# A change to a kernel

A Trainium2 kernel in raw Bass. Each change is traced through the code before it is run; then its result is given, and at the end why.

## The inputs

From the reference program:

~~~python
D_MODEL = 1024
BATCH = 1
SEQ = 512
DEPTH = 2
GRID_W = 64
CTX_LEN = 256
N_MIXERS = 4
HEAD_DIM = 64
ATTN_SCALE = HEAD_DIM ** -0.5
ROPE_THETA = 10000.0
NORM_EPS = 1e-6
Q_BLOCK = 128
N_MOD = 6
DA_HEADS = D_MODEL // (2 * HEAD_DIM)
NA_HEADS = D_MODEL // HEAD_DIM
NA_ROWS_MAX = 8
NA_COLS = 16
LRU_WIDTH = D_MODEL
LRU_BLOCK = 256
LRU_BLOCKS = LRU_WIDTH // LRU_BLOCK
LRU_CONV = 4
LRU_C = 8.0
GQA_Q_HEADS = D_MODEL // HEAD_DIM
GQA_KV_HEADS = GQA_Q_HEADS // 4
D_FF = 4 * D_MODEL
N_MIXERS_2 = 2
N_ATT_LAYERS = (DEPTH + 1) // 2
N_SSM_LAYERS = DEPTH // 2
ATT_HEADS = 16
ATT_KV_HEADS = 4
ATT_GROUP = ATT_HEADS // ATT_KV_HEADS
ATT_DIM = ATT_HEADS * HEAD_DIM
ATT_IN_DIM = ATT_DIM + 2 * ATT_KV_HEADS * HEAD_DIM
WINDOW = 128
BLOCK = 128
SPAN = BLOCK + 2 * WINDOW
ROPE_BASE = 10000.0
ROPE_AXIS_DIM = HEAD_DIM // 2
SSM_D_INNER = 2 * D_MODEL
SSM_HEAD_DIM = 64
SSM_HEADS = SSM_D_INNER // SSM_HEAD_DIM
SSM_GROUPS = 4
SSM_GROUP_HEADS = SSM_HEADS // SSM_GROUPS
def setup_inputs(seed=0):
    out = dict(first_inputs(seed))
    for name, value in second_inputs(seed + 1).items():
        if name != "x":
            out[name + "_2"] = value
    return out
def setup_inputs(seed=0):
    import zlib
    import numpy as np
    out = dict(_drawn_inputs(seed))
    spreads = {}
    factors = {'norm1_g': 8.0,
     'norm2_g': 4.361,
     'a_q_norm_g': 8.0,
     'a_k_norm_g': 8.0,
     'a_lambda_q1': 8.0,
     'a_lambda_k1': 8.0,
     'a_lambda_q2': 8.0,
     'a_lambda_k2': 8.0,
     'a_subln_g': 8.0,
     'b_q_norm_g': 8.0,
     'b_k_norm_g': 8.0,
     'b_rpb': 54.398,
     'ctx_2': 6.304,
     'c_ctx_2': 3.811,
     'b_mod_2': 3.087,
     'att_sink_2': 8.0,
     'ssm_conv_b_2': 8.0,
     'ssm_d_2': 8.0,
     'ssm_norm_g_2': 33.51}
    for name, (base, spread) in spreads.items():
        noise = np.random.default_rng([zlib.crc32(name.encode()), seed]).standard_normal(out[name].shape)
        drawn = base * np.exp(spread * noise) if base else spread * noise
        out[name] = jnp.asarray(drawn.astype(out[name].dtype))
    for name, factor in factors.items():
        out[name] = (out[name] * factor).astype(out[name].dtype)
    return out
~~~

## The kernel

This version passes the check below. Parts that the changes do not touch are left out, as marked.

~~~python
from contextlib import ExitStack, contextmanager
import numpy as np
import concourse.bass as bass
from concourse import mybir
P = 128
D = 1024
KD = D // P
LAT_TILES, CTX_TILES = 4, 2
TOK_TILES = LAT_TILES + CTX_TILES
N_LAT, N_CTX = LAT_TILES * P, CTX_TILES * P
N_TOK = N_LAT + N_CTX
GRID_W = 64
HEAD_DIM = 64
PAIRS = D // (2 * HEAD_DIM)
SLAB_K, SLAB_N = 4, 512
# ... lines 16 to 19 left out
ALPHA = (2.0 * 2) ** 0.25
NORM_EPS = 1e-6
LN_EPS = 1e-5
NEG = -1e30
EXP = "exp_and_others"
WINDOW_COLS = 16
N_ROWS = N_LAT // GRID_W
KV_HEADS = 4
# ... lines 28 to 42 left out
class Chain:
    def __init__(self, eng, sem, start=0):
        self.eng, self.sem, self.start, self.k = eng, sem, start, 0
    def __call__(self, ins):
        self.k += 1
        ins.then_inc(self.sem.h, 1)
        self.eng.wait_ge(self.sem.h, self.sem.n + self.start + self.k)
# ... lines 50 to 53 left out
        self.count, self.half = count, half
def columns_stream(w, n_slabs, col0=0):
    rows = w.rearrange("(k p) n -> p k n", p=P)
    return Stream(n_slabs, lambda n, h: rows[:, h * SLAB_K:(h + 1) * SLAB_K, ds(col0 + n * SLAB_N, SLAB_N)])
def rows_stream(w):
    rows = w.rearrange("(k p) n -> p k n", p=P)
# ... lines 60 to 71 left out
def load_half(K, sp, g, h, src, first=False):
# ... lines 73 to 83 left out
def stream_loads(K, sp, stage, load_mod=None):
# ... lines 85 to 112 left out
def engines(K):
    if K.shared is not None:
        yield K.shared
    else:
        with K.nc.Block() as block:
            yield block
# ... lines 119 to 121 left out
        K.shared = block
        yield
        K.shared = None
        K.feed = None
# ... lines 126 to 152 left out
    def __init__(self, K, src, k_tiles, classes, gate, pairs=None, scan=None):
# ... lines 154 to 161 left out
    def evacuated(self, K, pe, k, c=None):
# ... lines 163 to 179 left out
    def __init__(self, K, kind, tiles, out, rows=None, junk=None):
        self.kind, self.tiles, self.out = kind, tiles, out
        self.rows, self.loaded = rows, K.small_loaded.n
# ... lines 183 to 202 left out
        link = Chain(dve, K.dve_chain)
# ... lines 204 to 244 left out
        link = Chain(act, K.act_chain)
# ... lines 246 to 262 left out
        def _(sp):
            sp.wait_ge(*behind)
            for out, src in pairs:
                sp.dma_start(out, src.partition_broadcast(P)).then_inc(K.small_loaded.h, 16)
# ... lines 267 to 269 left out
        self.src, self.tiles, self.gain, self.bias = src, tiles, gain, bias
# ... lines 271 to 285 left out
    feed, K.feed = K.feed, None
# ... lines 287 to 292 left out
    def __init__(self, K, stream, next_stream, chunked=False, unrolled=False):
# ... lines 294 to 296 left out
        self.last, self.before_turns = next_stream is None, False
# ... lines 298 to 313 left out
def gemm_stage(K, stream, nxt, k_tiles, tiles, evacuate, evac_on, hi_t=None, lo_t=None, hold=False, norm=None, affine=None, behind=None, turning=None,
               before_turns=False):
# ... lines 316 to 335 left out
        part = n % per if unrolled else 0
# ... lines 337 to 367 left out
        part = n % per if unrolled else per - 1
# ... lines 369 to 382 left out
        def _(sp):
            stream_loads(K, sp, st)
        @block.scalar
        def _(act):
            def body(n, ahead):
                if ahead:
                    split_hi(K, act, st.g0 + n + 1, 0)
                reads(act, n, "act")
                if ahead and not (hold and n == held):
                    split_hi(K, act, st.g0 + n + 1, 1)
            ahead_loop(act, st, body)
# ... lines 394 to 412 left out
            def _(pool):
                turning.pool_swaps(K, pool)
        if evac_on == "dve":
            @block.gpsimd
            def _(pool):
                blocks = stream.count // per
                pool.wait_ge(K.small_loaded.h, K.small_loaded.n)
                pool.wait_ge(K.gained.h, K.gained.n)
                with pool.Fori(0, blocks) as n:
                    for j, t in enumerate(tiles):
                        residual_add(K, pool, K.scaled.n + nt * n + j, t, n, j)
        @block.tensor
        def _(pe):
            if unrolled:
                for n in range(stream.count):
                    pe_body(n, None)
            else:
                with pe.Fori(0, stream.count) as n:
                    pe_body(n, None)
    K.held = st.g0 + stream.count if hold else None
# ... lines 433 to 445 left out
def mlp_stage(K, stream, nxt, tiles, mod=None, hold=False, norm=None):
# ... lines 447 to 495 left out
        def _(sp):
            stream_loads(K, sp, st, load_mod if mod else None)
# ... lines 498 to 568 left out
        def _(pool):
            pool.wait_ge(K.gained.h, K.gained.n)
            with pool.Fori(0, chunks) as c:
                for h in range(2):
                    for j, t in enumerate(tiles):
                        residual_add(K, pool, sc0 + 2 * nt * c + h * nt + j, t, h, j)
# ... lines 575 to 655 left out
    K.held = st.g0 + 2 * chunks if hold and not st.last else None
# ... lines 657 to 671 left out
def operand_stage(K, src, k_tiles, ctx, dst_hi, dst_lo, scale=None, bias=None, norm=None, affine=None, feat=None, gate=None, gate_scale=1.0,
                  loads=(), feeds=True, by_pairs=False, late=None, scan=None, by_columns=False):
# ... lines 674 to 676 left out
    tiles = TOK_TILES if ctx else LAT_TILES
    cols = tiles * P
    feat = feat or K.feat
    held, K.held = K.held, None
# ... lines 681 to 707 left out
            def _(sp):
                sp.wait_ge(K.added.h, K.scaled.n)
                if scan is not None:
                    scan.sp_regions(sp)
                for out, src in loads:
                    sp.dma_start(out, src).then_inc(K.small_loaded.h, 16)
                sp.wait_ge(K.small_loaded.h, sm0 + 16 * len(loads))
        @block.vector
        def _(dve):
            if norm is not None:
                norm.rest(K, dve)
            lo_parts(dve)
# ... lines 720 to 780 left out
        K.feed = Feed(fl0, operand=operand) if late is None else LateFeed(fl0, operand, late, K.scale_done.n)
class Modulation:
    def __init__(self, layer, w, first=0):
        self.layer, self.w, self.first = layer, w.rearrange("(k p) n -> p k n", p=P), first
# ... lines 785 to 793 left out
        mm = pe.transpose(out[:, b * P:(b + 1) * P], rows[:, b * P:(b + 1) * P], K.ident[:, :])
# ... lines 795 to 816 left out
    def turns(self, K, pe, part):
        for i in range(2):
            pe.wait_ge(K.row_out.h, self.ro0 + 2 * part + i + 1)
            mod_turns(K, pe, self.bank(K, part, i), K.first_rows[part][:, i, :], 4).then_inc(K.mod_turned.h, 1)
    def sums(self, K, dve, part):
        link = Chain(dve, K.dve_chain)
# ... lines 823 to 865 left out
    blocks = 4
    rows = w_mod.rearrange("(k p) n -> p k n", p=P)
# ... lines 868 to 975 left out
    K.held = 0
# ... lines 977 to 980 left out
        mm = pe.matmul(K.bank[6 - 2 * cls + k // 4][:, (k % 4) * P:(k % 4 + 1) * P],
                       K.modT[:, part * KD + k, cls:cls + 1].to_broadcast([P, P]), K.ident[:, :], start=True, stop=True)
    mm.then_inc(K.mm_done.h, 1)
def gate_evacuations(K, act, mm0, classes, scale=1.0):
# ... lines 985 to 989 left out
def scale_stage(K, part, gain_at=None, bias_at=None):
# ... lines 991 to 1041 left out
def heads_gemm_stage(K, stream, nxt, parts, gains, rope=None, bias=False):
# ... lines 1043 to 1046 left out
    loads = 2 + (2 if rope else 0)
# ... lines 1048 to 1214 left out
    K.held = st.g0 + stream.count
# ... lines 1216 to 1249 left out
    def __init__(self, pair, tile, keys, masks=None, unrotated=()):
        self.pair, self.tile, self.keys, self.masks, self.unrotated = pair, tile, keys, masks or {}, unrotated
        self.nk = len(keys)
        self.at = (0, self.nk)
    def span(self, m):
        return slice(self.at[m] * P, (self.at[m] + self.nk) * P)
    def segments(self):
        runs = []
        for i, kt in enumerate(self.keys):
# ... lines 1259 to 1264 left out
        blocks = range(heads * self.nk)
# ... lines 1266 to 1282 left out
        ins = pool.tensor_tensor(g[:, m], g[:, m], K.window_mask[:, :, :], ALU.add)
    ins.then_inc(K.g_ready.h, 1)
def turn_stage(K, items, loads=(), rounded=(), copies=(), bias=False, turned_first=None):
    sm0, st0, sr0, sg0 = K.small_loaded.n, K.src_turned.n, [s.n for s in K.src_read], K.staged.n
    copied = len(items) - len(copies)
    (g_held, K.held), used = (K.held, None), 2 * K.slabs
    ev0, ro0, pc0 = K.evacuated.n, K.rotated.n, K.pool_chain.n
    bank = lambda i: K.bank[(i - len(items)) % 8]
    blocks = lambda i, part: bank(i).rearrange("p (a b) -> p a b", a=4)[:, :, part]
# ... lines 1292 to 1295 left out
            def _(sp):
                load_half(K, sp, *K.last_load)
# ... lines 1298 to 1312 left out
            def _(pool):
                pool.wait_ge(K.evacuated.h, ev0)
                pool.wait_ge(K.rotated.h, ro0)
                for dst, src in copies:
                    pool.tensor_copy(dst, src).then_inc(K.staged.h, 1)
        if bias:
            @block.gpsimd
            def _(pool):
                pool.wait_ge(K.small_loaded.h, sm0 + 16 * len(loads))
                for p in range(3):
                    pool.memset(bias_of(K, p)[:, :, 1, :], 0.0)
                for p in range(3):
                    mask_bias(K, pool, p)
# ... lines 1326 to 1368 left out
def attention_stage(K, units, q_of, k_of, values, out, diff=False, sink=False, mod=None, squares=False):
# ... lines 1370 to 1373 left out
    p_mat, pT_mat = (K.p_mat_diff, K.pT_mat_diff) if diff else (K.p_mat, K.pT_mat)
    chunks = [u.chunks(heads) for u in units]
    base = {s: s.n for s in (K.s_done, K.s_read, K.nm_done, K.p_done, K.inv_done, K.w_done, K.o_done, K.o_read,
                             *K.pt_done, *K.pt_read, K.mod_used, K.row_out, K.mod_turned, K.mod_summed)}
    at = lambda s, k: base[s] + k + 1
    ml0, sq0 = K.mod_loaded[0].n, K.sq_done.n
    S = [K.psum[:, 2 * m:2 * m + 2, :].rearrange("p a b -> p (a b)") for m in range(2)]
    TB = [K.bank[4 + c] for c in range(2 if diff else 3)]
    OB, MB = (K.bank[6], K.bank[7]) if diff else (K.bank[7], None)
# ... lines 1383 to 1389 left out
    turned = [K.src_read[e].n for e in range(2)]
    with engines(K) as block:
# ... lines 1392 to 1483 left out
        def _(act):
            def copied(v):
                act.wait_ge(K.o_done.h, at(K.o_done, v - 2))
                for c, blocks in enumerate(chunks[v]):
                    act.wait_ge(K.pt_done[c].h, at(K.pt_done[c], order[v, c]))
                    n = len(blocks) * P
                    act.activation(pT_mat[:, v % 2, c * 4 * P:c * 4 * P + n], TB[c][:, 0:n], ACT.Copy).then_inc(K.pt_read[c].h, 1)
            def probabilities(v):
# ... lines 1492 to 1496 left out
                for m in range(2):
# ... lines 1498 to 1500 left out
                    act.activation(p, p, ACT.Exp, bias=K.neg_max[:, v % 4, m:m + 1],
                                   scale=-1.0, accum_out=K.p_sum[:, v % 4, m:m + 1]).then_inc(K.p_done.h, 1)
# ... lines 1503 to 1524 left out
        def _(dve):
            link = Chain(dve, K.dve_chain)
            def minima(v):
# ... lines 1528 to 1537 left out
                if sink:
                    dve.wait_ge(K.s_read.h, at(K.s_read, 2 * v + 1))
                    pair = slice(2 * u.pair, 2 * u.pair + 2)
# ... lines 1541 to 1543 left out
            def inverse_sums(v):
                dve.wait_ge(K.p_done.h, at(K.p_done, 2 * v + 1))
                if sink:
                    link(dve.tensor_tensor(K.p_sum[:, v % 4, :], K.p_sum[:, v % 4, :], K.sink_exp[:, v % 4, :], ALU.add))
                if diff:
                    dve.wait_ge(K.o_read.h, at(K.o_read, v - 4))
                dve.reciprocal(K.p_inv[:, v % 4, :], K.p_sum[:, v % 4, :]).then_inc(K.inv_done.h, 1)
# ... lines 1551 to 1557 left out
            def finish(v):
# ... lines 1559 to 1602 left out
def window_attention_stage(K, context):
    nc = K.nc
    batches = [(p, (2 * i, 2 * i + 1)) for p in range(PAIRS) for i in range(LAT_TILES // 2)]
    NB = len(batches)
    base = {s: s.n for s in (K.s_done, K.s_read, K.p_done, K.inv_done, K.o_done, K.o_read, K.g_ready, K.pt_done[0], K.pt_read[0])}
    upto = lambda s, count: (s.h, base[s] + count)
    bank_of = lambda i, m: K.bank[2 * i + m]
    turning = lambda c: K.bank[4 + c % 3]
    OB = K.bank[7]
    LOCAL = 2 * P
    def keys_of(t):
        return (4, 5, 0, 3) if t == 0 else (t - 1, t, 4, 5)
    turned = [K.src_read[e].n for e in range(2)]
    with engines(K) as block:
        @block.sync
        def _(sp):
            sp.wait_ge(*upto(K.s_read, 2 * LAT_TILES))
            sp.dma_start(*context).then_inc(K.ctx_loaded.h, 16)
            for p in range(3, PAIRS):
                sp.wait_ge(*upto(K.s_read, 2 * LAT_TILES * (p - 1)))
                load_bias(K, sp, p)
        @block.gpsimd
        def _(pool):
            for p in range(3, PAIRS):
                mask_bias(K, pool, p)
        @block.tensor
        def _(pe):
            def scores(b):
                p, tiles = batches[b]
                for i, t in enumerate(tiles):
                    v = 2 * b + i
                    keys = keys_of(t)
                    for half in range(2):
                        first, second = keys[2 * half:2 * half + 2]
                        for m in range(2):
                            rows = slice(m * HEAD_DIM, (m + 1) * HEAD_DIM)
                            if half == 0:
                                pe.wait_ge(*upto(K.s_read, 2 * (v - 2) + m + 1))
# ... lines 1641 to 1643 left out
                    mm.then_inc(K.s_done.h, 1)
            def turns(b):
                for i in range(2):
                    pe.wait_ge(*upto(K.p_done, 2 * (2 * b + i) + 2))
                    for m in range(2):
                        c = 4 * b + 2 * i + m
                        pe.wait_ge(*upto(K.pt_read[0], c - 2))
                        for n in range(4):
                            mm = pe.transpose(turning(c)[:, n * P:(n + 1) * P], K.p_win[:, b % 2, i, m, n * P:(n + 1) * P], K.ident[:, :])
                        mm.then_inc(K.pt_done[0].h, 1)
            def weighted(b):
                p, tiles = batches[b]
                pe.wait_ge(*upto(K.pt_read[0], 4 * b + 4))
                pe.wait_ge(*upto(K.o_read, b))
# ... lines 1658 to 1663 left out
                pe.wait_ge(*upto(K.inv_done, b + 1))
# ... lines 1665 to 1668 left out
                mm.then_inc(K.o_done.h, 1)
            for e in range(2):
                pe.wait_ge(K.src_read[e].h, turned[e])
# ... lines 1672 to 1679 left out
            pe.wait_ge(*upto(K.o_read, NB))
        @block.scalar
        def _(act):
            def probabilities(b):
                for i in range(2):
                    for m in range(2):
                        act.wait_ge(*upto(K.s_read, 2 * (2 * b + i) + m + 1))
                        p = K.p_win[:, b % 2, i, m, :]
                        act.activation(p, p, ACT.Exp, bias=K.win_min[:, b % 2, i, m:m + 1], scale=-1.0,
                                       accum_out=K.win_sum[:, b % 3, i, m:m + 1]).then_inc(K.p_done.h, 1)
            def copied(b):
                act.wait_ge(*upto(K.o_done, b - 1))
                for i in range(2):
                    for m in range(2):
                        c = 4 * b + 2 * i + m
                        act.wait_ge(*upto(K.pt_done[0], c + 1))
                        act.activation(K.pT_win[:, b % 2, i, m, :], turning(c)[:, :], ACT.Copy).then_inc(K.pt_read[0].h, 1)
            act.preload_act_table_set(EXP)
            for s in range(-1, NB):
                if s >= 0:
                    copied(s)
                if s + 1 < NB:
                    probabilities(s + 1)
        @block.vector
        def _(dve):
            link = Chain(dve, K.dve_chain)
            def minima(b):
                p, tiles = batches[b]
                for i, t in enumerate(tiles):
                    dve.wait_ge(*upto(K.s_done, 2 * b + i + 1))
                    if b >= 2:
                        dve.wait_ge(*upto(K.pt_done[0], 4 * (b - 2) + 2 * i + 2))
                    if t == 0:
                        dve.wait_ge(*upto(K.g_ready, p + 1))
                    for m in range(2):
                        g = bias_of(K, p)[:, m].rearrange("p a x -> p (a x)")[:, LOCAL * (t == 0):LOCAL * (t == 0) + 2 * LOCAL]
                        dve.tensor_tensor_reduce(K.p_win[:, b % 2, i, m, :], bank_of(i, m)[:, :], g, 1.0, 3e38, ALU.add, ALU.min,
                                                 K.win_min[:, b % 2, i, m:m + 1]).then_inc(K.s_read.h, 1)
            def inverse_sums(b):
                dve.wait_ge(*upto(K.p_done, 4 * b + 4))
                dve.wait_ge(*upto(K.o_done, b - 1))
                dve.reciprocal(K.win_inv[:, b % 2, :, :], K.win_sum[:, b % 3, :, :]).then_inc(K.inv_done.h, 1)
            def finish(b):
                p, tiles = batches[b]
                dve.wait_ge(*upto(K.o_done, b + 1))
                link(dve.tensor_copy(K.win_rows[:, :], OB[:, LOCAL:2 * LOCAL]))
                out = K.qkv[:, tiles[0]:tiles[1] + 1, p * P:(p + 1) * P]
                as_tiles = lambda ap: ap.rearrange("p (t q) -> p t q", q=P)
                dve.tensor_tensor(out, as_tiles(OB[:, 0:LOCAL]), as_tiles(K.win_rows[:, :]), ALU.mult).then_inc(K.o_read.h, 1)
            for s in range(-2, NB):
                if s >= 1:
                    inverse_sums(s - 1)
                if s + 2 < NB:
                    minima(s + 2)
                if s >= 1:
                    finish(s - 1)
            inverse_sums(NB - 1)
            finish(NB - 1)
            K.dve_chain.n += link.k
    for s, count in ((K.s_done, 2), (K.s_read, 4), (K.p_done, 4), (K.inv_done, 1), (K.o_done, 1), (K.o_read, 1), (K.pt_done[0], 4),
                     (K.pt_read[0], 4)):
# ... lines 1741 to 1746 stand in the diff
    def feature(self, K, pe, kk, j, nt):
        if j == 0:
            pe.wait_ge(K.feat_lo.h, self.lo + kk + 1)
    def ready(self, K, pe, kk, k, j):
        if j == 0:
            pe.wait_ge(K.feat_lo.h, self.lo + kk + k + 1)
def window_split_stage(K, gate):
# ... lines 1754 to 1762 left out
    with engines(K) as block:
        @block.scalar
        def _(act):
            act.wait_ge(K.o_read.h, K.o_read.n)
            for k in range(KD):
                for src, at in pieces(k):
                    ins = act.activation(at(grid(K.hT_hi, k)), src, ACT.Copy)
                ins.then_inc(K.feat_hi.h, 1)
            gate_evacuations(K, act, mm0, 1)
        @block.vector
        def _(dve):
            for k in range(KD):
                dve.wait_ge(K.feat_hi.h, fh0 + k + 1)
                for src, at in pieces(k):
                    ins = dve.tensor_tensor(at(grid(K.hT_lo, k)), src, at(grid(K.hT_hi, k)).bitcast(F32), ALU.subtract)
                ins.then_inc(K.feat_lo.h, 1)
        @block.tensor
        def _(pe):
            gate_rows(K, pe, gate, 0)
# ... lines 1782 to 1785 left out
    K.feed = SplitFeed(fl0)
def split_stage(K, src, tiles, gate, gate_scale=1.0):
    fh0, fl0, mm0 = K.feat_hi.n, K.feat_lo.n, K.mm_done.n
    classes = 2 if tiles > LAT_TILES else 1
    part = lambda ap, t: ap[:, :, t * P:(t + 1) * P]
    source = lambda t: src[:, t, 0:D].rearrange("p (k c) -> p k c", c=P)
    with engines(K) as block:
        @block.scalar
        def _(act):
            act.wait_ge(K.o_read.h, K.o_read.n)
            for t in range(tiles):
                act.activation(part(K.hT_hi, t), source(t), ACT.Copy).then_inc(K.feat_hi.h, 1)
            gate_evacuations(K, act, mm0, classes, gate_scale)
        @block.vector
        def _(dve):
            for t in range(tiles):
                dve.wait_ge(K.feat_hi.h, fh0 + t + 1)
                dve.tensor_tensor(part(K.hT_lo, t), source(t), part(K.hT_hi, t).bitcast(F32), ALU.subtract)\
                   .then_inc(K.feat_lo.h, 1)
        @block.tensor
        def _(pe):
            for cls in range(classes):
                gate_rows(K, pe, gate, cls)
# ... lines 1809 to 1812 left out
    K.feed = Feed(fl0, (K.gate_done.h, K.gate_done.n))
# ... lines 1814 to 1816 left out
        def _(act):
            norm.roots(K, act)
        @block.vector
        def _(dve):
            norm.rest(K, dve)
        @block.sync
        def _(sp):
            for j, t in enumerate(norm.tiles):
                sp.wait_ge(K.normed.h, norm.nr0 + j + 1)
                sp.dma_start(out[t * P:(t + 1) * P, :], norm.out[:, t, :]).then_inc(K.stored.h, 16)
            sp.wait_ge(K.stored.h, K.stored.n + 16 * norm.n)
# ... lines 1828 to 1849 left out
        def _(sp):
            sp.wait_ge(K.added.h, K.scaled.n)
            for out, src in pairs:
                sp.dma_start(out, src).then_inc(K.small_loaded.h, 16)
    K.small_loaded.n += 16 * len(pairs)
class Steps:
# ... lines 1856 to 1863 left out
    def pe_columns(self, K, pe):
        pe.wait_ge(K.feat_done.h, K.feat_done.n)
        pe.transpose(K.bank[6][:, 0:TAPS * 24], K.conv_rows[0:TAPS * 24, :], K.ident[0:TAPS * 24, 0:TAPS * 24])
        pe.transpose(K.bank[7][:, 0:48], K.vec_rows[0:48, :], K.ident[0:48, 0:48]).then_inc(K.turned.h, 1)
# ... lines 1868 to 1881 left out
    def act_columns(self, K, act):
        act.wait_ge(K.turned.h, self.tr0 + 1)
# ... lines 1884 to 1894 left out
        act.activation(e, e, ACT.Exp, scale=-1.0).then_inc(K.act_chain.h, 1)
        act.wait_ge(K.act_chain.h, self.ac0 + 3)
        act.activation(e, e, ACT.Ln, bias=K.one[:, 0:1]).then_inc(K.act_chain.h, 1)
# ... lines 1898 to 1939 left out
        def _(sp):
            sp.wait_ge(K.normed.h, nr)
            sp.dma_start(K.x_dram.rearrange("(t p) n -> p t n", p=P), K.x[:, 0:LAT_TILES, :]).then_inc(K.x_stored.h, 16)
            stream_loads(K, sp, st)
        @block.gpsimd
        def _(pool):
            steps.pool_negative(K, pool)
# ... lines 1947 to 2090 left out
        self.g, self.d, self.tile, self.slot, self.first = group, direction, tile, slot, first
SLOTS = 2 * LAT_TILES
# ... lines 2093 to 2112 left out
        def _(sp):
            sp.wait_ge(K.conv_done.h, K.conv_done.n)
            sp.wait_ge(K.silu_done.h, K.silu_done.n)
            sp.wait_ge(K.back_done.h, K.back_done.n)
            for out, src in ((K.d_skip[:, :], d_skip.partition_broadcast(P)), (K.tri[:, :, :], K.c_tri), (K.ones[:, :], K.c_ones),
                             (K.order_mask[:, :, :], K.c_order_mask), (K.scan_sel[:, :, :], K.c_scan_sel)):
                sp.dma_start(out, src).then_inc(K.small_loaded.h, 16)
# ... lines 2120 to 2124 left out
def scan_stage(K):
# ... lines 2126 to 2130 left out
    base = {s: s.n for s in (K.small_loaded, K.scan_staged, K.cs_done, K.cs_read, K.decay_done, K.dts_done, K.turned, K.b_read,
                             K.cb_done, K.cb_read, K.bd_done, K.bc_done, K.l_done, K.m_done, K.yd_done, K.yd_read, K.yo_done,
                             K.y_read, K.y_added, K.y_whole, K.xd_done, K.st_done, K.state_done, K.xdts_done, K.ln_done, K.y_done, K.ss_done,
                             K.std_done, K.rstd_done, K.scaled_act, K.scaled_dve)}
    z0 = [s.n for s in K.z_tile]
    upto = lambda s, count: (s.h, base[s] + count)
# ... lines 2137 to 2140 left out
    at = lambda d, t, g: d * TOK_TILES * H32 + t * H32 + g * GH
# ... lines 2142 to 2160 left out
        act.activation(cols(t, g), cols(t, g), ACT.Copy, scale=K.y_rstd[:, p:p + 1]).then_inc(K.scaled_act.h, 1)
# ... lines 2162 to 2201 left out
    with engines(K) as block:
        @block.sync
        def _(sp):
            for j in range(LAT_TILES):
                sp.wait_ge(K.z_stored[j].h, K.z_stored[j].n)
            for p in range(G * LAT_TILES):
                g, t = tile_at(p)
                if g:
                    sp.wait_ge(*upto(K.ss_done, p - LAT_TILES + 1))
                sp.dma_start(K.z_g[:, t, :], K.z_dram[t * P:(t + 1) * P, g * GROUP_W:(g + 1) * GROUP_W]).then_inc(K.z_tile[t].h, 16)
# ... lines 2212 to 2405 left out
        def _(dve):
# ... lines 2407 to 2435 left out
            def finish(p):
                gated_by_z(dve, p)
# ... lines 2438 to 2458 left out
            turned = K.psum[:, 0:2, :].rearrange("p b (x d l) -> p (b x) d l", d=2, l=P)
# ... lines 2460 to 2462 left out
            for d in range(2):
                low = slice(64 * d + 32, 64 * d + 64)
# ... lines 2465 to 2478 left out
            for s in range(N):
# ... lines 2480 to 2498 left out
                if s + 2 == N:
                    first = (G - 1) * LAT_TILES
                    dve.wait_ge(*upto(K.std_done, 1))
                    dve.reciprocal(K.y_rstd[:, 0:first], K.y_std[:, 0:first]).then_inc(K.rstd_done.h, 1)
# ... lines 2503 to 2519 left out
        def _(sp):
            for out, src in pairs:
                sp.dma_start(out, src).then_inc(K.small_loaded.h, 16)
            sp.wait_ge(K.small_loaded.h, sm0 + 16 * len(pairs))
# ... lines 2524 to 2528 left out
def program(nc, A, out):
# ... lines 2530 to 2532 left out
    with ExitStack() as ctx:
        def place(name, shape, offset, dtype=F32):
            return nc.alloc_sbuf_tensor_at(name, shape, dtype, offset=offset)
        top = -(-nc.sbuf_base // 32) * 32
        end = nc.sbuf_usable_end
        class Cursor:
            def __init__(self, at, end=end):
                self.at, self.end = at, end
            def put(self, name, shape, dtype=F32):
                tensor = place(name, shape, self.at, dtype)
                self.at += -(-4 * int(np.prod(shape[1:])) // 32) * 32
                assert self.at <= self.end, (name, self.at, self.end)
                return tensor
# ... lines 2546 to 2551 left out
        tile_bytes = TOK_TILES * D * 4
        H = region(2 * tile_bytes)
# ... lines 2554 to 2619 left out
        K.mod_row_wide = place("mod_row_wide", [P, 6 * P], c.at)
        K.mod_acc = c.put("mod_acc", [P, 2, 6 * P])
        K.lam_in = place("lam_in", [P, 4, HEAD_DIM], H + 20 * 1024)
        K.qkv = place("qkv", [P, TOK_TILES, 3 * D], R)
        c = Cursor(qkv_end, R + R_BYTES)
        K.head_gain = c.put("head_gain", [P, 2, HEAD_DIM])
        K.rope_cos = c.put("rope_cos", [P, LAT_TILES, HEAD_DIM])
        K.rope_sin = c.put("rope_sin", [P, LAT_TILES, HEAD_DIM])
# ... lines 2628 to 2635 stand in the diff
        c = Cursor(H)
        K.p_mat_diff = c.put("p_mat_diff", [P, 4, 2 * N_TOK])
        K.pT_mat_diff = c.put("pT_mat_diff", [P, 2, N_TOK])
# ... lines 2639 to 2648 stand in the diff
        K.G = [w.put(f"G{k}", [P, 2, 3, 2 * P]) for k in range(2)]
        K.win_rows = w.put("win_rows", [P, 2 * P])
        K.win_min = w.put("win_min", [P, 2, 2, 2])
        K.win_sum = w.put("win_sum", [P, 3, 2, 2])
# ... lines 2653 to 2665 stand in the diff
        c = Cursor(tables_at, R + R_BYTES)
        K.cos_axes = place("cos_axes", [P, LAT_TILES, HEAD_DIM], qkv_end + 8 * 1024)
        K.sin_axes = place("sin_axes", [P, LAT_TILES, HEAD_DIM], qkv_end + 9 * 1024)
        K.swap_c = place("swap_c", [P, 2, SLAB_N], R + 56 * 1024)
        K.slab_sq = c.put("slab_sq", [P, 2, SLAB_N])
        K.slab_swap = c.put("slab_swap", [P, 2, SLAB_N])
        c = Cursor(R, R + R_BYTES)
        K.qkv2 = c.put("qkv2", [P, TOK_TILES, 3 * SLAB_N])
# ... lines 2674 to 2733 left out
        K.psum = ctx.enter_context(nc.psum_tensor("psum", [P, 8, 512], F32))
        K.bank = [K.psum[:, b, :] for b in range(8)]
        K.x_dram = nc.dram_tensor("x_rest", [N_LAT, D], F32).ap()
# ... lines 2737 to 2740 left out
        def sem(name, credit=CREDIT):
            s = Sem(ctx.enter_context(nc.semaphore(name)), credit)
            if credit:
                K.credited.append(s)
            return s
# ... lines 2746 to 2763 left out
        K.turned = sem("turned")
# ... lines 2765 to 2777 left out
        K.dve_chain = sem("dve_chain")
# ... lines 2779 to 2790 left out
        K.rotated = sem("rotated")
        K.staged = sem("staged")
        K.rounded = sem("rounded")
        K.src_turned = sem("src_turned")
        K.src_read = [sem(f"src_read{e}") for e in range(2)]
        K.b_read = sem("b_read")
        K.s_done = sem("s_done")
        K.s_read = sem("s_read")
# ... lines 2799 to 2804 stand in the diff
        K.o_read = sem("o_read")
        K.rel_loaded = sem("rel_loaded", 0)
        K.g_loaded = [sem(f"g_loaded{b}", 0) for b in range(2)]
        K.g_ready = sem("g_ready")
# ... lines 2809 to 2842 left out
        K.pt_read = [sem(f"pt_read{b}") for b in range(3)]
# ... lines 2844 to 2858 left out
        def modulated(first_shift):
            return dict(scale=lambda k, cls: K.mod_scale[:, k, cls:cls + 1],
                        bias=lambda k, cls: K.modT[:, first_shift * KD + k, cls:cls + 1])
# ... lines 2862 to 2890 left out
        def queries_between_keys():
            items = [turned_between(t, h * 4 * P) if h < 2 else turned_in_place(K.qkv, t, h * 4 * P, 1.0) for h in (0, 2, 1, 3)
                     for t in (latent if h < 2 else every)]
            first = list(range(1, len(items) + 1))
# ... lines 2895 to 2906 left out
        with together(K):
# ... lines 2908 to 2919 left out
            mixed = [4, 0, 1, 5, 2, 3]
# ... lines 2921 to 2947 left out
            operand_stage(K, x_at, KD, True, K.hT_hi, K.hT_lo, **modulated(0))
            early_loads(K, ((K.cos_axes[:, :, :], A["const_cos_axes"]), (K.sin_axes[:, :, :], A["const_sin_axes"])))
            K.rope_cos, K.rope_sin = K.cos_axes, K.sin_axes
            gemm_stage(K, **next_streams(), k_tiles=KD, tiles=every, evacuate=to(K.qkv2), evac_on="act",
                       turning=Turning(K, (SLAB_N, SLAB_N, KV_HEADS * HEAD_DIM)), hold=True, before_turns=True)
# ... lines 2953 to 2970 stand in the diff
            norm = Norm(K, "layer", every, K.xhat)
            gemm_stage(K, **next_streams(), k_tiles=KD, tiles=every, evacuate=gated, evac_on="dve", hold=True, norm=norm)
            scale_stage(K, 4, MIX_GAIN_AT, MIX_BIAS_AT)
            operand_stage(K, xhat_at, KD, True, K.hT_hi, K.hT_lo, **normalised(), norm=norm, gate=5, gate_scale=1 / ALPHA,
# ... lines 2975 to 2990 left out
        with together(K):
            scan_stage(K)
            operand_stage(K, lambda t, k: K.x_tok[:, t, k * P:(k + 1) * P], 16, False, K.yT_hi, K.yT_lo, scan=K.scan_end,
                          scale=lambda k, cls: K.vec_cols[:, 32 + k:33 + k], feat=K.y_feat, gate=2, gate_scale=1 / ALPHA,
                          loads=[(K.x[:, 0:LAT_TILES, :], K.x_dram.rearrange("(t p) n -> p t n", p=P))])
# ... lines 2996 to 3008 left out
def constants():
# ... lines 3010 to 3016 left out
    c["cos_pairs"] = lay(np.repeat(np.cos(ang), 2, axis=-1))
    c["sin_pairs"] = lay(np.stack([-np.sin(ang), np.sin(ang)], axis=-1).reshape(N_LAT, HEAD_DIM))
    ar, ac = row[:, None] * inv, col[:, None] * inv
    c["cos_axes"] = lay(np.concatenate([np.cos(ar), np.cos(ar), np.cos(ac), np.cos(ac)], axis=-1))
    c["sin_axes"] = lay(np.concatenate([-np.sin(ar), np.sin(ar), -np.sin(ac), np.sin(ac)], axis=-1))
    q, k = np.arange(P)[:, None], np.arange(2 * P)[None, :]
    near = k // N_ROWS - q // N_ROWS
# ... lines 3024 to 3030 stand in the diff
    step, head = row // 64 * LAT_TILES + row % 32 // GROUP_HEADS, row % GROUP_HEADS
    c["scan_sel"] = np.stack([step[:, None] == np.arange(2 * LAT_TILES), head[:, None] == np.arange(GROUP_HEADS)], axis=1).astype(np.float32)
    return c
_INS = ["x", "c", "ctx", "c_ctx", "norm1_g", "norm2_g", "w_mod", "b_mod", "w_mlp1", "w_mlp2", "a_w_qkv", "a_q_norm_g", "a_k_norm_g",
        "a_lambda_q1", "a_lambda_k1", "a_lambda_q2", "a_lambda_k2", "a_subln_g", "a_w_o", "b_w_qkv", "b_q_norm_g", "b_k_norm_g",
        "b_rpb", "b_w_o", "c_2", "ctx_2", "c_ctx_2", "w_mod_2", "b_mod_2", "ln_mix_g_2", "ln_mix_b_2", "ln_ff_g_2", "ln_ff_b_2",
        "att_w_in_2", "att_w_out_2", "att_sink_2", "ssm_w_in_2", "ssm_conv_w_2", "ssm_conv_b_2", "ssm_dt_bias_2", "ssm_a_log_2",
        "ssm_d_2", "ssm_norm_g_2", "ssm_w_out_2", "ff_w1_2", "ff_w2_2"]
def kernel(**inputs):
# ... lines 3040 to 3044 left out
    arrays, A = {}, {}
    for name in _INS:
        a = _np.ascontiguousarray(inputs[name])
        arrays[f"in_{name}"] = a
        A[name] = nc.dram_tensor(f"in_{name}", a.shape, _mybir.dt.from_np(a.dtype), kind="ExternalInput").ap()
    for name, a in constants().items():
        arrays[f"const_{name}"] = a
        A[f"const_{name}"] = nc.dram_tensor(f"const_{name}", a.shape, _mybir.dt.from_np(a.dtype), kind="ExternalInput").ap()
# ... lines 3053 to 3056 left out
~~~

## The check

Each version is built for the chip and then run in the instruction-level simulator with its race detector on. The run must end, and the outputs must be finite and agree with the reference within bounds. A version can fail by a data race, a semaphore race, a deadlock, NaN or inf, wrong values, a read of memory that it has not written, or a refusal by the build. The simulator fills memory that was never written with NaN and refuses most reads of bytes that still belong to an earlier tile. The race detector takes semaphore waits and drains, with what follows from them, as order. Queue order serves between TensorE's matmuls and transposes, except in the row-tile case below; on another engine it does not order a compute instruction's write after an earlier compute instruction's read, whatever the distance. It also counts as data races, when nothing orders them, two engines on one PSUM bank and 32-partition quadrant, reads included; two matmuls from different row tiles of one tiling mode into one bank and quadrant; and two Pool instructions in which different Q7 cores both read or both write the same 16 partitions, the cores being counted from each operand's start partition. A wait on an engine's compute instruction covers its earlier compute instructions. Most reads of SBUF or PSUM bytes last written under another tensor's name are refused, padding included.

## Change 1, to the kernel above

~~~diff
--- before.py
+++ after.py
@@ -1741,6 +1741,168 @@
         s.n += count * NB
     K.g_ready.n += PAIRS
     K.ctx_loaded.n += 16
+def near_attention_stage(K):
+    nc = K.nc
+    batches = [(p, tiles) for p in range(PAIRS) for tiles in ((1, 4), (0, 3), (2, 5))]
+    NB = len(batches)
+    base = {s: s.n for s in (K.s_done, K.s_read, K.nm_done, K.p_done, K.sink_done, K.inv_done, K.o_done, K.o_read, K.small_loaded,
+                             K.pt_done[0], K.pt_read[0])}
+    upto = lambda s, count: (s.h, base[s] + count)
+    S = [K.psum[:, 2 * m:2 * m + 2, :].rearrange("p a b -> p (a b)") for m in range(2)]
+    turning = lambda c: K.bank[4 + c % 3]
+    OB = K.bank[7]
+    def keys_of(t):
+        if t >= LAT_TILES:
+            return [(4, False), (5, False)]
+        near = lambda *tiles: [(kt, True) for kt in tiles if 0 <= kt < LAT_TILES]
+        return near(t - 1, t) + [(4, False), (5, False)] + near(t + 1)
+    def blocks_of(tiles):
+        return [(i, kt) for i, t in enumerate(tiles) for kt, _ in keys_of(t)]
+    def first_of(tiles, i):
+        return 0 if i == 0 else len(keys_of(tiles[0]))
+    def span(tiles, i):
+        first = first_of(tiles, i)
+        return slice(first * P, (first + len(keys_of(tiles[i]))) * P)
+    def pieces_of(tiles, i):
+        runs, at = [], first_of(tiles, i)
+        for n, (kt, rotated) in enumerate(keys_of(tiles[i])):
+            if runs and runs[-1][1] + runs[-1][2] == kt and runs[-1][3] == rotated and (at + n) % 4:
+                runs[-1][2] += 1
+            else:
+                runs.append([at + n, kt, 1, rotated])
+        return runs
+    def chunks_of(tiles):
+        blocks = blocks_of(tiles)
+        return [(m, blocks[c:c + 4], c) for c in (0, 4) for m in range(2)]
+    turned = [K.src_read[e].n for e in range(2)]
+    with engines(K) as block:
+        @block.tensor
+        def _(pe):
+            def scores(b):
+                p, tiles = batches[b]
+                pe.wait_ge(*upto(K.s_read, 4 * b))
+                for i, t in enumerate(tiles):
+                    for n, (at, kt, count, rotated) in enumerate(pieces_of(tiles, i)):
+                        for m in range(2):
+                            rows = slice(m * HEAD_DIM, (m + 1) * HEAD_DIM)
+                            q = (K.roped if rotated else K.qkv2)[rows, t, p * P:(p + 1) * P]
+                            mm = pe.matmul(S[m][:, at * P:(at + count) * P], q, K.kT[rows, p // 2, kt * P:(kt + count) * P],
+                                           start=True, stop=True, skip_group_check=True)
+                    mm.then_inc(K.s_done.h, 1)
+            def turns(b):
+                p, tiles = batches[b]
+                for c, (m, blocks, first) in enumerate(chunks_of(tiles)):
+                    pe.wait_ge(*upto(K.p_done, 4 * b + 2 * blocks[-1][0] + m + 1))
+                    pe.wait_ge(*upto(K.pt_read[0], 4 * b + c - 2))
+                    for n in range(len(blocks)):
+                        mm = pe.transpose(turning(4 * b + c)[:, n * P:(n + 1) * P],
+                                          K.p_near[:, b % 2, m, (first + n) * P:(first + n + 1) * P], K.ident[:, :])
+                    mm.then_inc(K.pt_done[0].h, 1)
+            def weighted(b):
+                p, tiles = batches[b]
+                pe.wait_ge(*upto(K.pt_read[0], 4 * b + 4))
+                pe.wait_ge(*upto(K.o_read, b))
+                blocks = blocks_of(tiles)
+                value = D + (KV_HEADS + p // 2) * HEAD_DIM
+                for n, (i, kt) in enumerate(blocks):
+                    first, last = n == first_of(tiles, i), n + 1 == len(blocks) or blocks[n + 1][0] != i
+                    for m in range(2):
+                        pe.matmul(OB[m * HEAD_DIM:(m + 1) * HEAD_DIM, i * P:(i + 1) * P], K.qkv2[:, kt, value:value + HEAD_DIM],
+                                  K.pT_near[:, b % 2, m, n * P:(n + 1) * P], start=first, stop=last)
+                pe.wait_ge(*upto(K.inv_done, b + 1))
+                for i in range(2):
+                    for m in range(2):
+                        mm = pe.matmul(OB[m * HEAD_DIM:(m + 1) * HEAD_DIM, (2 + i) * P:(3 + i) * P],
+                                       K.near_inv[:, b % 2, i, m:m + 1].to_broadcast([P, HEAD_DIM]), K.ident[:, :], start=True, stop=True)
+                mm.then_inc(K.o_done.h, 1)
+            for e in range(2):
+                pe.wait_ge(K.src_read[e].h, turned[e])
+            for s in range(-2, NB):
+                if s >= 0:
+                    turns(s)
+                if s + 2 < NB:
+                    scores(s + 2)
+                if s >= 1:
+                    weighted(s - 1)
+            weighted(NB - 1)
+            pe.wait_ge(*upto(K.o_read, NB))
+        @block.scalar
+        def _(act):
+            def probabilities(b):
+                p, tiles = batches[b]
+                act.wait_ge(*upto(K.nm_done, b + 1))
+                for i in range(2):
+                    for m in range(2):
+                        part = K.p_near[:, b % 2, m, span(tiles, i)]
+                        act.activation(part, part, ACT.Exp, bias=K.near_min[:, b % 2, i, m:m + 1], scale=-1.0,
+                                       accum_out=K.near_sum[:, b % 3, i, m:m + 1]).then_inc(K.p_done.h, 1)
+                act.activation(K.near_sink[:, b % 3, :, :], K.near_sink[:, b % 3, :, :], ACT.Exp).then_inc(K.sink_done.h, 1)
+            def copied(b):
+                p, tiles = batches[b]
+                act.wait_ge(*upto(K.o_done, b - 1))
+                for c, (m, blocks, first) in enumerate(chunks_of(tiles)):
+                    act.wait_ge(*upto(K.pt_done[0], 4 * b + c + 1))
+                    n = len(blocks) * P
+                    act.activation(K.pT_near[:, b % 2, m, first * P:first * P + n], turning(4 * b + c)[:, 0:n], ACT.Copy)\
+                       .then_inc(K.pt_read[0].h, 1)
+            act.preload_act_table_set(EXP)
+            for s in range(-1, NB):
+                if s >= 0:
+                    copied(s)
+                if s + 1 < NB:
+                    probabilities(s + 1)
+        @block.vector
+        def _(dve):
+            link = Chain(dve, K.dve_chain)
+            def minima(b):
+                p, tiles = batches[b]
+                low = K.near_min[:, b % 2, :, :]
+                if b >= 2:
+                    dve.wait_ge(*upto(K.pt_done[0], 4 * (b - 1)))
+                for i, t in enumerate(tiles):
+                    dve.wait_ge(*upto(K.s_done, 2 * b + (i + 1 if len(keys_of(tiles[0])) == 4 else 2)))
+                    at = span(tiles, i)
+                    for m in range(2):
+                        part, lowest = K.p_near[:, b % 2, m, at], K.near_min[:, b % 2, i, m:m + 1]
+                        if t < LAT_TILES:
+                            mask = K.near_mask[:, P * (t == 0):P * (t == 0) + at.stop - at.start]
+                            ins = dve.tensor_tensor_reduce(part, S[m][:, at], mask, 1.0, 3e38, ALU.add, ALU.min, lowest)
+                        else:
+                            ins = dve.tensor_scalar(part, S[m][:, at], 1.0, 3e38, ALU.mult, ALU.min, accum_out=lowest)
+                        ins.then_inc(K.s_read.h, 1)
+                dve.wait_ge(*upto(K.s_read, 4 * b + 4))
+                pair = slice(2 * p, 2 * p + 2)
+                of_pair = lambda ap: ap[:, pair].unsqueeze(1).to_broadcast([P, 2, 2])
+                link(dve.tensor_tensor(low, low, of_pair(K.sink_neg), ALU.min))
+                dve.tensor_tensor(K.near_sink[:, b % 3, :, :], low, of_pair(K.sink_b), ALU.add).then_inc(K.nm_done.h, 1)
+            def inverse_sums(b):
+                dve.wait_ge(*upto(K.sink_done, b + 1))
+                total = K.near_sum[:, b % 3, :, :]
+                link(dve.tensor_tensor(total, total, K.near_sink[:, b % 3, :, :], ALU.add))
+                dve.wait_ge(*upto(K.o_done, b - 1))
+                dve.reciprocal(K.near_inv[:, b % 2, :, :], total).then_inc(K.inv_done.h, 1)
+            def finish(b):
+                p, tiles = batches[b]
+                dve.wait_ge(*upto(K.o_done, b + 1))
+                link(dve.tensor_copy(K.near_rows[:, :], OB[:, 2 * P:4 * P]))
+                out = K.qkv2[:, tiles[0]:tiles[1] + 1:tiles[1] - tiles[0], p * P:(p + 1) * P]
+                as_tiles = lambda ap: ap.rearrange("p (t q) -> p t q", q=P)
+                dve.tensor_tensor(out, as_tiles(OB[:, 0:2 * P]), as_tiles(K.near_rows[:, :]), ALU.mult).then_inc(K.o_read.h, 1)
+            dve.wait_ge(*upto(K.small_loaded, 0))
+            link(dve.tensor_scalar(K.sink_neg[:, :], K.sink_b[:, :], -1.0, None, ALU.mult))
+            for s in range(-2, NB):
+                if s >= 1:
+                    inverse_sums(s - 1)
+                if s + 2 < NB:
+                    minima(s + 2)
+                if s >= 1:
+                    finish(s - 1)
+            inverse_sums(NB - 1)
+            finish(NB - 1)
+            K.dve_chain.n += link.k
+    for s, count in ((K.s_done, 2), (K.s_read, 4), (K.nm_done, 1), (K.p_done, 4), (K.sink_done, 1), (K.inv_done, 1), (K.o_done, 1), (K.o_read, 1),
+                     (K.pt_done[0], 4), (K.pt_read[0], 4)):
+        s.n += count * NB
 class SplitFeed(Feed):
     def by_features(self, kk, k_tiles):
         return kk < k_tiles - SLAB_K
@@ -2628,8 +2790,9 @@
         tables_at = c.at
         K.sink_b = c.put("sink_b", [P, 16])
         K.sink_neg = c.put("sink_neg", [P, 16])
+        K.near_mask = place("near_mask", [P, 5 * P], c.at)
         K.window_mask = c.put("window_mask", [P, 2, 2 * P])
-        K.near_mask = c.put("near_mask", [P, 2, P])
+        c.put("near_mask_end", [P, P])
         c = Cursor(H)
         K.head_sq = c.put("head_sq", [P, 2, 2 * D])
         K.head_swap = c.put("head_swap", [P, 2, 2 * D])
@@ -2639,10 +2802,6 @@
         K.mod_slab = c.put("mod_slab", [P, KD, SLAB_N])
         K.mod_row = c.put("mod_row", [P, SLAB_N])
         assert c.at <= H + 2 * tile_bytes
-        c = Cursor(H)
-        K.p_mat = c.put("p_mat", [P, 3, 2 * N_TOK])
-        K.pT_mat = c.put("pT_mat", [P, 2, 2 * N_TOK])
-        after_p = c.at
         w = Cursor(H)
         K.p_win = w.put("p_win", [P, 2, 2, 2, 4 * P])
         K.pT_win = w.put("pT_win", [P, 2, 2, 2, 4 * P])
@@ -2653,13 +2812,17 @@
         K.win_inv = w.put("win_inv", [P, 2, 2, 2])
         assert w.at <= H + 2 * tile_bytes
         K.G_first = place("G_first", [P, 2, 3, 2 * P], X + LAT_TILES * D * 4)
-        c = Cursor(after_p)
+        c = Cursor(H)
+        K.p_near = c.put("p_near", [P, 2, 2, 8 * P])
+        K.pT_near = c.put("pT_near", [P, 2, 2, 8 * P])
         K.kT = c.put("kT", [P, KV_HEADS, N_TOK])
-        K.ident_a = c.put("ident_a", [P, P], F32R)
-        K.near_mask_r = c.put("near_mask_r", [P, 2, P], F32R)
+        K.near_rows = c.put("near_rows", [P, 2 * P])
+        K.near_min = c.put("near_min", [P, 2, 2, 2])
+        K.near_sum = c.put("near_sum", [P, 3, 2, 2])
+        K.near_inv = c.put("near_inv", [P, 2, 2, 2])
+        K.near_sink = c.put("near_sink", [P, 3, 2, 2])
         assert c.at <= H + 2 * tile_bytes
         K.square_a = place("square_a", [P, P], tables_at)
-        K.inv_rows = place("inv_rows", [P, P], H + 2 * tile_bytes - 4 * P)
         K.k_twice = place("k_twice", [P, TOK_TILES, KV_HEADS * P], H)
         K.rel_table = [place(f"rel_table{h}", [2 * PAIRS, N_ROWS // 2, REL_WIDTH, N_ROWS], H + (12 + 24 * h) * 1024) for h in range(2)]
         K.rel_in = place("rel_in", [2 * PAIRS, REL_ROWS, REL_COLS], H + 22 * 1024)
@@ -2799,6 +2962,7 @@
         K.nm_done = sem("nm_done")
         K.p_done = sem("p_done")
         K.w_done = sem("w_done")
+        K.sink_done = sem("sink_done")
         K.inv_done = sem("inv_done")
         K.pt_done = [sem(f"pt_done{b}") for b in range(3)]
         K.o_done = sem("o_done")
@@ -2953,18 +3117,8 @@
             turn_stage(K, [turned_in_place(K.qkv2, t, h * 4 * P, -SCALE) for t in every for h in range(2)]
                        + [turned_in_place(K.roped, t, h * 4 * P, -SCALE) for t in latent for h in range(2)]
                        + [doubled_keys(t) for t in every], copies=[doubling(t) for t in every],
-                       loads=[(K.sink_b[:, :], A["att_sink_2"][0].partition_broadcast(P)), (K.near_mask[:, :, :], A["const_near_mask"])],
-                       rounded=[(K.near_mask_r[:, :, :], K.near_mask[:, :, :]), (K.ident_a[:, :], K.ident[:, :])])
-            units = []
-            for p in range(PAIRS):
-                for t in mixed:
-                    near = [s for s in (t - 1, t, t + 1) if 0 <= s < LAT_TILES] if t < LAT_TILES else []
-                    masks = {s: K.near_mask_r[:, 0 if s < t else 1, :] for s in near if s != t}
-                    units.append(Unit(p, t, [4, 5] + near, masks, unrotated=(4, 5)))
-            attention_stage(K, units, lambda pair, t, unrotated: (K.qkv2 if unrotated else K.roped)[:, t, pair * P:(pair + 1) * P],
-                            lambda pair, kt, n, rows: K.kT[rows, pair // 2, kt * P:(kt + n) * P],
-                            lambda pair, m, kt: K.qkv2[:, kt, D + (KV_HEADS + pair // 2) * HEAD_DIM:D + (KV_HEADS + pair // 2 + 1) * HEAD_DIM],
-                            lambda pair, t: K.qkv2[:, t, pair * P:(pair + 1) * P], sink=True)
+                       loads=[(K.sink_b[:, :], A["att_sink_2"][0].partition_broadcast(P)), (K.near_mask[:, :], A["const_near_mask"])])
+            near_attention_stage(K)
             split_stage(K, K.qkv2, TOK_TILES, 2, 1 / ALPHA)
             row_loads(K, ((K.mix_gain[:, :], A["ln_mix_g_2"][0]), (K.mix_bias[:, :], A["ln_mix_b_2"][0])),
                       (K.feat_lo.h, K.feat_lo.n))
@@ -3024,7 +3178,8 @@
     inside = np.stack([(near >= 0) & (near < WINDOW_COLS), q // (P // 2) == k // P], axis=1)
     c["window_mask"] = np.where(inside, 0, -NEG).astype(np.float32)
     q, k = np.arange(P)[:, None], np.arange(P)[None, :]
-    c["near_mask"] = np.stack([np.where(k >= q, 0, -NEG), np.where(k <= q, 0, -NEG)], axis=1).astype(np.float32)
+    none = np.zeros((P, P))
+    c["near_mask"] = np.concatenate([np.where(k >= q, 0, -NEG), none, none, none, np.where(k <= q, 0, -NEG)], axis=1).astype(np.float32)
     c["tri"] = np.stack([q <= k, q >= k], axis=1).astype(np.float32)
     c["order_mask"] = np.where(c["tri"] > 0, 0, NEG).astype(np.float32)
     row = np.arange(P)
~~~

### Trace

1. Hunks in order.
 - `near_attention_stage` is new: 24 batches, S in banks 0-3, turning banks 4-6, OB bank 7. It uses semaphores s_done, s_read, nm_done, p_done, sink_done, inv_done, o_done, o_read, pt_done[0], pt_read[0].
 - `near_mask` becomes [P, 5P], placed over `window_mask` plus a 512-byte tail.
 - `p_mat`, `pT_mat`, `after_p`, `ident_a`, `near_mask_r` and `inv_rows` go. `p_near`, `pT_near`, a moved `kT`, `near_rows`, `near_min`, `near_sum`, `near_inv` and `near_sink` come.
 - Semaphore `sink_done` is added.
 - The call site drops `rounded` and the units and calls the new stage.
 - The mask constant becomes [128, 640].

2. Space in H, 2·6·1024·4 = 49152 bytes. `p_near` is 2·2·1024·4 = 16384 and `pT_near` 16384; `kT` 4·768·4 = 12288 ends at 45056; `near_rows` 1024 gives 46080; the small ones 32+64+32+64 give 46272. It fits. The mask area takes 2048+512 = 2560 bytes where 3072 stood, exactly the 5·128·4 bytes of `near_mask`.

3. Shapes by hand. Tiles (1,4): keys 0,1,4,5,2 then 4,5, seven blocks. (0,3): 0,4,5,1 then 2,3,4,5, eight. (2,5): 1,2,4,5,3 then 4,5, seven. Pieces for tile 1: [0, kt 0, 2], [2, kt 4, 2], [4, kt 2, 1]. Tile 4: [5, kt 4, 2]. Tile 3: [4, kt 2, 2], [6, kt 4, 2], because the rotated flag stops 3 and 4 merging. No piece crosses a multiple of four blocks, so each matmul stays in one 2 KiB bank.

4. Do two row tiles share a bank? m=0 uses rows 0-63 into S[0] (banks 0,1), m=1 rows 64-127 into S[1] (banks 2,3). They do not meet. Weighted matmuls contract over all 128 partitions.

5. Can DVE read a bank that PE is writing? For (0,3) the first tile fills banks 0 and 2, the second 1 and 3; DVE waits 2b+1, then 2b+2. For seven-block batches tile 0 spills into bank 1/3, and the wait is 2b+2 for both tiles. The next scores wait `s_read, 4 * b`. Turning bank: index q=4b+c waits pt_read q-2, which is the read of q-3. OB: `pe.wait_ge(*upto(K.o_read, b))`. Every reuse has its wait. At b=0, `turned` on both src_read semaphores covers the turn stage's bank reads.

6. Accumulation in bank 7. `first` is true at n=0 and n=len(keys of tile 0); tile 0's group is complete before tile 1's start clears bits. The Trainium skill's PSUM page says first_mm clears bits, not data, over the bank and the written quadrants. m=0 and m=1 lie in quadrants 0-1 and 2-3, so interleaving them is safe, and the reciprocal matmuls accumulate nothing.

7. Mask and sign. q carries -SCALE, so S is the negated score. Tile 1 takes mask 0:640: previous, three zeros, next, matching keys 0,1,4,5,2. Tile 0 takes 128:640: zeros over 0,4,5 and next over 1. Tile 3 takes 0:512: previous over 2. Exp computes exp(-part + min) with part = -s, hence exp(s - max); masked 1e30 gives 0. `low = min(low, -sink)` and `near_sink = low + sink`, so its exp joins the sum correctly. Context tiles get no mask, as the removed code had; rotated queries meet only latent keys, also as before.

8. Is `p_near[b%2]` overwritten early? `minima(b)` waits pt_done 4(b-1), all turns of b-2, and those waited on all p_done of b-2. So ACT's bias reads of `near_min[b%2]` are over too. DVE's own earlier read of `near_min` for `near_sink` precedes nm_done, which ACT awaited. For b<2 the bytes may be `k_twice`; its PE reads come before the scores on PE, and s_done covers them.

9. Triple buffers. `near_sum[b%3]`: ACT writes b+3 after nm_done b+4; DVE issues `inverse_sums(b)` at s=b+1, ahead of `minima(b+3)`, so that wait covers the reciprocal's read. `near_sink[b%3]`: DVE rewrites it in `minima(b+3)`; its earlier read sits inside `link`, which waits for completion, and `sink_done` covered ACT's write. Ordered.

10. Double buffers. `near_inv[b%2]`: `o_done, b - 1` is weighted(b-2). `pT_near[b%2]`: the same count on ACT. `near_rows`: does finish(b) write over finish(b-1)'s read on one engine? finish(b) waits o_done b+1, and weighted(b) waited o_read b, so the read is finished.

11. Chunks. For (1,4), chunk 3 holds blocks 4-6, last i=1, m=1: wait p_done 4b+4. Chunk 0 waits 4b+1. ACT posts in the order i, m, so the counts match. Transposes and copies touch only 7 blocks where 7 were written; nothing unwritten is read.

12. Deadlock run. PE: scores(0), scores(1) (s_read 4), turns(0), scores(2), turns(1), scores(3), weighted(0). DVE: minima(0), minima(1), minima(2) (pt_done 4), then inverse_sums(0), minima(3) (pt_done 8), finish(0). ACT: probabilities(0), copied(0), probabilities(1), copied(1). In a middle trip, scores(s+2) needs minima(s+1), which needs turns(s-1), already issued. weighted(s-1) needs inverse_sums(s-1), which has only finish(s-2) and minima(s+1) before it. turns(s) needs copied(s), which needs weighted(s-2). The tail: weighted(23) waits inv_done 24, posted by the trailing `inverse_sums(NB - 1)`. No cycle.

13. Output. Slices 1:5:3, 0:4:3 and 2:6:3 pick the two tiles; the overwritten columns are this batch's own q, already read by its scores. Values lie at columns ≥1280. One operand is PSUM, one SBUF, which DVE allows. The following `split_stage` has ACT wait all o_read, and DVE follow feat_hi, so overlaid `hT` writes come after every reader.

14. Mask load. `near_mask` is wholly written by DMA under its own name; DVE waits `upto(K.small_loaded, 0)` before any mask read. The `rounded` wait on the load disappears, and this wait replaces it. The lines ordering that DMA after `slab_sq` readers are left out; the old `sink_b` and mask already lay in both halves of `slab_sq`. `attention_stage` names `K.p_mat` only in the non-diff branch, which loses its printed caller. Other uses of the removed names, and the count of semaphores, are not visible.

15. `tensor_scalar` with op1 `min` and `accum_out` is an operand form not matched by printed code; the Trainium skill's Vector page speaks of an op that also writes out its accumulator but does not say which op folds it. If op1 folds, as with the neighbouring reduce, the minimum is right.

16. Weighing: no printed line yields a fault. The riskiest new access is the DVE read of S while PE scores the second tile, closed by `i + 1 if len(keys_of(tiles[0])) == 4 else 2`. The remaining doubt is the accumulator form and the hidden lines. The forecast is a pass.

Verdict before the run: it passes the check (chance of passing: 86 in 100).

### Result

The version passed the check. It also gave the right result on a Trainium2 chip.

## Why change 1 passed

A near version failed with a data race:

~~~text
PsumBankConflict: PSUM bank conflict (core 0): DVE READ(psum) and the earlier PE WRITE(psum) both use PSUM bank 1, partitions 0-31, and nothing orders them: the earlier instruction is PE instruction #9106 and engine DVE is only synchronized with PE instructions through #9105.
Prior Instruction I-13635 :  PE Matmult wait:S[s_read]>=167 out=[dt.float32@psum_set+640:[[4096, 128], [1, 256]]] in=[dt.float32@kT_139_set+512:[[3072, 64], [1, 256]], dt.float32@qkv2_155_set+6144:[[9216, 64], [1, 128]]] start_tensor_calc=True stop_tensor_calc=True tile_size=(64, 128) tile_position=(0, 0) 
[cut]
~~~

From that version to this one:

~~~diff
--- before.py
+++ after.py
@@ -1781,10 +1781,9 @@
             def scores(b):
                 p, tiles = batches[b]
+                pe.wait_ge(*upto(K.s_read, 4 * b))
                 for i, t in enumerate(tiles):
                     for n, (at, kt, count, rotated) in enumerate(pieces_of(tiles, i)):
                         for m in range(2):
                             rows = slice(m * HEAD_DIM, (m + 1) * HEAD_DIM)
-                            if n == 0:
-                                pe.wait_ge(*upto(K.s_read, 4 * (b - 1) + 2 * i + m + 1))
                             q = (K.roped if rotated else K.qkv2)[rows, t, p * P:(p + 1) * P]
                             mm = pe.matmul(S[m][:, at * P:(at + count) * P], q, K.kT[rows, p // 2, kt * P:(kt + count) * P],
@@ -1862,5 +1861,5 @@
                     dve.wait_ge(*upto(K.pt_done[0], 4 * (b - 1)))
                 for i, t in enumerate(tiles):
-                    dve.wait_ge(*upto(K.s_done, 2 * b + i + 1))
+                    dve.wait_ge(*upto(K.s_done, 2 * b + (i + 1 if len(keys_of(tiles[0])) == 4 else 2)))
                     at = span(tiles, i)
                     for m in range(2):
~~~

The place most easily broken is PSUM banks 1 and 3. In batch (1, 4), tile 1 has five key blocks, so its span covers blocks 0 to 4 and spills one block into bank 1 (bank 3 for m=1); tile 4 then starts at block 5 of the same bank.

The near version's DVE waited only `2 * b + i + 1`, so it could read tile 1's span after tile 1's matmuls while PE scored tile 4. The message shows this: the earlier PE write goes to `psum_set+640`, which is bank 1, column 128, block 5, with `kT` offset 512 (tile 4's keys) and query tile 4 of `qkv2`, head pair 0. DVE is synchronised only through #9105; the write is #9106. The DVE reader is not printed; likely it is `minima(0)`, i=0, m=0.

Now `(i + 1 if len(keys_of(tiles[0])) == 4 else 2)` waits for both tiles unless the first fills exactly one bank. In the other direction, `pe.wait_ge(*upto(K.s_read, 4 * b))` stops the first tile of a next batch, where it spills (tile 1 or tile 2), from writing bank 1 while DVE still reads the previous batch's second tile; that half has no message of its own (not run).

The deciding rule, that two engines on one bank and quadrant need order, is in the message; that different columns do not help is on the skill's PSUM page.

The trace in hindsight. The forecast was right. Steps 5 and 16 decided it: they name the seven-block spill into bank 1/3 and the `s_done` and `s_read` waits that close it. Step 15 cites a page that speaks of an op that also writes out its accumulator. The pass settles step 15's doubt over `tensor_scalar` with `accum_out`, and step 14's doubts over removed names, the semaphore count and the mask load. Steps 8, 13 and 14 lean in part on left-out lines: the turn stage's reads of `k_twice`, the overlay of `hT`, and the readers of `slab_sq`.

To carry over. When packed spans of two tiles share PSUM banks and quadrants, check that the reader of the first span waits for every matmul that writes any of its banks there, or that the later matmuls wait for that reader, and that the next batch's writes wait for every reader of those banks, not only for readers of the same columns.
